# A change to a kernel

A Trainium2 kernel in Tile for eight cores. Each change is traced through the code before it is run; then its result is given, and at the end why.

## The inputs

From the reference program:

~~~python
D_MODEL = 2048
BATCH = 1
SEQ = 256
DEPTH = 1
MLA_HEADS = 16
MLA_Q_RANK = 512
MLA_KV_RANK = 256
MLA_NOPE_DIM = 128
MLA_ROPE_DIM = 64
MLA_V_DIM = 128
ROPE_THETA = 10000.0
SWA_Q_HEADS = 32
SWA_KV_HEADS = 4
SWA_HEAD_DIM = 64
SWA_GROUP = SWA_Q_HEADS // SWA_KV_HEADS
WINDOW = 128
BLOCK = 128
REL_BUCKETS = 32
REL_MAX_DIST = 128
D_FF = 5632
CONV_WIDTH = 3
N_BRANCHES = 2
EPS = 1e-6
MLA_WIDTH = MLA_HEADS * MLA_V_DIM
SWA_WIDTH = SWA_Q_HEADS * SWA_HEAD_DIM
SWA_KV_WIDTH = SWA_KV_HEADS * SWA_HEAD_DIM
IN_SPLITS = (MLA_Q_RANK, MLA_KV_RANK, MLA_ROPE_DIM, SWA_WIDTH, SWA_KV_WIDTH, SWA_KV_WIDTH, N_BRANCHES * D_MODEL)
IN_COLS = MLA_Q_RANK + MLA_KV_RANK + MLA_ROPE_DIM + SWA_WIDTH + 2 * SWA_KV_WIDTH + N_BRANCHES * D_MODEL
kernel_name = "hybrid_mla_swa_gated_convffn"
_drawn_inputs = setup_float32
def setup_float32(seed: int = 0) -> dict:
    key = jax.random.key(0)
    ks = jax.random.split(key, 24)
    L = DEPTH
    f32 = jnp.float32
    def w(k, shape, fan_in):
        return jax.random.normal(k, shape, f32) * fan_in ** -0.5
    def gain(k, shape):
        return 1.0 + 0.05 * jax.random.normal(k, shape, f32)
    return {
        "x": jax.random.normal(ks[0], (BATCH, SEQ, D_MODEL), f32),
        "norm_mix_pre": gain(ks[1], (L, D_MODEL)),
        "norm_mix_post": gain(ks[2], (L, D_MODEL)),
        "norm_ffn_pre": gain(ks[3], (L, D_MODEL)),
        "norm_ffn_post": gain(ks[4], (L, D_MODEL)),
        "w_in": w(ks[5], (L, D_MODEL, IN_COLS), D_MODEL),
        "mla_q_norm": gain(ks[6], (L, MLA_Q_RANK)),
        "mla_w_q_up": w(ks[7], (L, MLA_Q_RANK, MLA_HEADS * (MLA_NOPE_DIM + MLA_ROPE_DIM)), MLA_Q_RANK),
        "mla_kv_norm": gain(ks[8], (L, MLA_KV_RANK)),
        "mla_w_kv_up": w(ks[9], (L, MLA_KV_RANK, MLA_HEADS * (MLA_NOPE_DIM + MLA_V_DIM)), MLA_KV_RANK),
        "swa_sinks": jax.random.normal(ks[10], (L, SWA_Q_HEADS), f32),
        "rel_bias_table": 0.5 * jax.random.normal(ks[11], (REL_BUCKETS, SWA_Q_HEADS), f32),
        "w_o_mla": w(ks[12], (L, MLA_WIDTH, D_MODEL), MLA_WIDTH),
        "w_o_swa": w(ks[13], (L, SWA_WIDTH, D_MODEL), SWA_WIDTH),
        "w_out": w(ks[14], (L, D_MODEL, D_MODEL), D_MODEL),
        "ffn_w_up": w(ks[15], (L, D_MODEL, 2 * D_FF), D_MODEL),
        "ffn_conv_w": w(ks[16], (L, CONV_WIDTH, D_FF), CONV_WIDTH),
        "ffn_conv_b": 0.01 * jax.random.normal(ks[17], (L, D_FF), f32),
        "ffn_w_down": w(ks[18], (L, D_FF, D_MODEL), D_FF),
    }
def setup_float32(seed=0):
    import zlib
    import numpy as np
    out = dict(_drawn_inputs(seed))
    spreads = {}
    factors = {'ffn_conv_b': 8.0}
    for name, (base, spread) in spreads.items():
        noise = np.random.default_rng([zlib.crc32(name.encode()), seed]).standard_normal(out[name].shape)
        drawn = base * np.exp(spread * noise) if base else spread * noise
        out[name] = __import__('jax').numpy.asarray(drawn.astype(out[name].dtype))
    for name, factor in factors.items():
        out[name] = (out[name] * factor).astype(out[name].dtype)
    return out
def setup_inputs():
    return {k: jnp.asarray(v).astype(jnp.bfloat16) for k, v in setup_float32(0).items()}
~~~

## The kernel

This version passes the check below. Parts that the changes do not touch are left out, as marked.

~~~python
import math
import numpy as np
import ml_dtypes
import concourse.bass as bass
import concourse.tile as tile
from concourse import mybir
BF = mybir.dt.bfloat16
F32 = mybir.dt.float32
ALU = mybir.AluOpType
ACT = mybir.ActivationFunctionType
AX = mybir.AxisListType
ALL8 = ("core_a", "core_b", "hbm")
EPS = 1e-6
NEG = -1e30
def input_shard_spec():
    return {
        "mla_w_q_up": (None, None, ALL8),
        "mla_w_kv_up": (None, None, ALL8),
        "swa_sinks": (None, ALL8),
        "rel_bias_table": (None, ALL8),
        "w_o_mla": (None, None, ALL8),
        "w_o_swa": (None, None, ALL8),
# ... lines 23 to 27 left out
def _bucket(n):
    n = np.maximum(n, 0)
    large = 16 + (np.log(np.maximum(n, 1).astype(np.float32) / np.float32(16)) / np.float32(math.log(128 / 16)) * 16).astype(np.int32)
    large = np.minimum(large, 31)
    return np.where(n < 16, n, large)
# ... lines 33 to 35 left out
    anti = ident[::-1].copy()
    ones = np.ones((128, 128), np.float32)
    tri = np.where(p[None, :] <= p[:, None], 0.0, NEG).astype(np.float32)
    c1 = np.concatenate([ident, anti, ones, tri], axis=1)
# ... lines 40 to 72 left out
def kernel(tc, ins, outs):
    nc = tc.nc
    V, S, P, T = nc.vector, nc.scalar, nc.gpsimd, nc.tensor
    ET = mybir.EngineType
    out = outs[0]
    c1n, c2n, c3n, seln, hotn = _consts()
    c1d, c2d, c3d, seld, hotd = (
        nc.inline_tensor(a, name=n)
        for a, n in ((c1n, "kc1"), (c2n, "kc2"), (c3n, "kc3"), (seln, "ksel"), (hotn, "khot"))
    )
    from contextlib import ExitStack
    with ExitStack() as st:
        main = st.enter_context(tc.sbuf_pool(name="main", bufs=1))
# ... lines 86 to 90 left out
        def bank(nm, shape=(128, 512), dt=F32):
            return ps.tile(list(shape), dt, name=nm, tag="ps", bufs=6)
        def tbank(nm, shape):
            return ps.tile(list(shape), BF, name=nm, tag="tp", bufs=2)
        def mm(o, l, r, start, stop):
            T.matmul(o, l, r, start=start, stop=stop, skip_group_check=True)
        def after(dma, ev):
            tc.add_manual_dep(dma.ins, ev.ins.name,
                              mybir.DependencyInfo(mybir.DependencyClass.Sync, mybir.DependencyReason.DATA),
                              reason="load paced behind an exchange")
        chain = []
        def paced(d, depth=2):
            if len(chain) >= depth:
                after(d, chain[-depth])
            chain.append(d)
        c1 = main.tile([128, 128], BF, name="c1")
        c1r = main.tile([128, 384], BF, name="c1r")
        G1 = early.tile([16, 128], BF, name="G1")
        S.dma_start(out=c1[:], in_=c1d[:, 0:128])
        S.dma_start(out=G1[:], in_=ins["norm_mix_pre"][0].rearrange("(a b) -> a b", b=128))
        S.preload_act_table_set("natural_log_exp_and_others")
        warm = early.tile([128, 128], BF, name="warm")
        V.memset(warm[:], 0.0)
        ecol = main.tile([128, 5], F32, name="ecol")
        for i, v in enumerate((256 * EPS, 512 * EPS, 2048 * EPS, EPS, 1.0)):
            V.memset(ecol[:, i:i + 1], v)
        def rsq(dst, src, tmp, i, scale=1.0):
            q = slice(None) if dst.shape[0] == 128 else i[1]
            c = i if isinstance(i, int) else i[0]
            S.activation(tmp, src, ACT.Ln, bias=ecol[q, c:c + 1], scale=scale)
            S.activation(dst, tmp, ACT.Exp, scale=-0.5)
        selk = early.tile([128, 2, 2, 64], BF, name="selk")
        selv = early.tile([128, 2, 2, 128], BF, name="selv")
        kpad = early.tile([128, 2, 256], BF, name="kpad")
        krpad = early.tile([128, 2, 256], BF, name="krpad")
        x = ins["x"][0]
        ident = c1[:]
        anti, ones, tri = (c1r[:, 128 * i:128 * i + 128] for i in range(3))
        xn = [p0.tile([128, 2048], BF, name=f"xn{h}") for h in range(2)]
        relT = early.tile([33, 4], BF, name="relT")
        V.memset(relT[:], 1.0)
        hot = early.tile([33, 384], BF, name="hot")
        P.dma_start(out=hot[:], in_=hotd[:, :])
        P.dma_start(out=relT[0:32, :], in_=ins["rel_bias_table"][:, :])
        def load_x(h, g):
            paced(nc.sync.dma_start(out=xn[h][:, 1024 * g:1024 * g + 1024], in_=x[128 * h:128 * h + 128, 1024 * g:1024 * g + 1024]), 5)
# ... lines 137 to 141 left out
        wu = p0.tile([128, 16, 256], BF, name="wu")
# ... lines 143 to 145 left out
        wqs = early.tile([128, 16, 256], BF, name="wqs")
# ... lines 147 to 149 left out
        sel = early.tile([128, 2, 64], BF, name="sel")
        nc.sync.dma_start(out=sel[:], in_=seld[bass.ds(pid * 128, 128), :].rearrange("p (t d) -> p t d", t=2))
        wq = early.tile([128, 4, 384], BF, name="wq")
        wkv = early.tile([128, 2, 512], BF, name="wkv")
        xown = [main.tile([128, 256], BF, name=f"xown{h}") for h in range(2)]
        sink = early.tile([128, 4], BF, name="sink")
        S.dma_start(out=sink[:], in_=ins["swa_sinks"][0:1, :].to_broadcast([128, 4]))
        G2 = early.tile([24, 128], BF, name="G2")
        V.memset(G2[:], 0.0)
        GA = early.tile([6, 128], BF, name="GA")
        cw = ins["ffn_conv_w"][0]
        P.dma_start(out=GA[0:4, :], in_=ins["mla_q_norm"][0].rearrange("(a b) -> a b", b=128))
        P.dma_start(out=GA[4:6, :], in_=ins["mla_kv_norm"][0].rearrange("(a b) -> a b", b=128))
        crecv = [early.tile([128, 8, 2, 128], BF, name=f"crecv{h}") for h in range(2)]
        orecv_s = [early.tile([128, 8, 2, 128], BF, name=f"orecv_s{h}") for h in range(2)]
        orecv_m = [early.tile([128, 8, 2, 128], BF, name=f"orecv_m{h}") for h in range(2)]
        e3 = [[main.tile([128, 1024], BF, name=f"e3_{h}{j}") for j in range(2)] for h in range(2)]
        hrecv = [[main.tile([128, 8, 128], BF, name=f"hrecv{h}{c}") for c in range(2)] for h in range(2)]
# ... lines 168 to 174 left out
        def send(cc, sl, dst, src, **kw):
            i = sn[0]
            sn[0] += 1
            inc = cc.remote_dma_broadcast_einops(dst, src, remote_sem=sl[i], **kw)
            cc.wait_inc(sl[i], inc, acquire=[dst])
        for t in (selv, kpad, krpad):
            V.memset(t[:], 0.0)
        xTg = early.tile([128, 16, 256], BF, name="xTg")
        rxcol = early.tile([128, 2], F32, name="rxcol")
        ssx = early.tile([128, 2], F32, name="ssx")
        onesf = early.tile([128, 128], F32, name="onesf")
        V.memset(onesf[:], 1.0)
        junk = p0.tile([128, 2048], BF, name="junk")
        rxb = early.tile([128, 256], F32, name="rxb")
        cb = [bank(f"cb{h}", (128, 2, 128)) for h in range(2)]
        csend = [early.tile([128, 2, 128], BF, name=f"csend{h}") for h in range(2)]
        dgs = []
        def x_tile(h, g):
            tp = tbank(f"tpx{h}{g}", (128, 8, 128))
            for k in range(8):
                T.transpose(tp[:, k, :], xn[h][:, 1024 * g + 128 * k:1024 * g + 128 * k + 128], ident)
            V.tensor_tensor(xTg[:, 8 * g:8 * g + 8, 128 * h:128 * h + 128], tp[:],
                            GX[:, 8 * g:8 * g + 8].unsqueeze(2).to_broadcast([128, 8, 128]), op=ALU.mult)
        def c_part(h, g):
            for m in range(2):
                for k in range(4 * g, 4 * g + 4):
                    mm(cb[h][:, m, :], wu[:, k, 128 * m:128 * m + 128], xTg[:, k, 128 * h:128 * h + 128], m == 0 and k == 0, k == 15)
        def x_stat(h):
            S.activation(junk[:], xn[h][:], ACT.Square, accum_out=ssx[:, h:h + 1])
            rsq(rxcol[:, h:h + 1], ssx[:, h:h + 1], ssx[:, h:h + 1], 3, 1.0 / 2048)
            dg = early.tile([128, 128], F32, name=f"dg{h}")
            S.activation(dg[:], ident, ACT.Copy, scale=rxcol[:, h:h + 1])
            dgs.append(dg)
        def c_rb(h):
            rb = bank(f"rb{h}", (128, 128))
            mm(rb[:], onesf[:], dgs[h][:], True, True)
            S.copy(rxb[:, 128 * h:128 * h + 128], rb[:])
        def c_fin(h):
            hs = slice(128 * h, 128 * h + 128)
            ev = V.tensor_tensor(csend[h][:], cb[h][:], rxb[:, hs].unsqueeze(1).to_broadcast([128, 2, 128]), op=ALU.mult)
            send(cc1, sems, crecv[h][:], csend[h][:], repeat="R p t f -> S p R t f")
            return ev
        wb = bank("wb")
        for i in range(24):
            mm(wb[:, 0:128], warm[:], warm[:], True, True)
        tg = tbank("tg", (128, 16))
        T.transpose(tg[:], G1[:], ident[0:16, 0:16])
        GX = early.tile([128, 16], F32, name="GX")
        V.tensor_copy(GX[:], tg[:])
# ... lines 224 to 226 left out
        rps = bank("rps", (4, 384))
        mm(rps[:], relT[:], hot[:], True, True)
        rsb = early.tile([4, 384], BF, name="rsb")
        S.copy(rsb[:], rps[:])
        H = early.tile([128, 4, 256], BF, name="H")
        for hd in range(4):
            row = rsb[hd:hd + 1, 0:256]
            P.dma_start(out=H[:, hd], in_=bass.AP(row.tensor, row.offset, [row.ap[0], [1, 128], [1, 256]]))
        x_stat(1)
        x_tile(1, 0)
        c_part(0, 0)
        x_tile(1, 1)
        c_part(0, 1)
        c_part(0, 2)
        c_rb(0)
        c_part(1, 0)
        c_part(1, 1)
        c_part(1, 2)
        c_part(0, 3)
        c_rb(1)
        c_fin(0)
        c_part(1, 3)
        ev_c = c_fin(1)
        p0_cm.close()
        mid = st.enter_context(tc.sbuf_pool(name="mid", bufs=1, side="right", reuse_waits="tile"))
        pieces = ((0, 2, 0), (2, 5, 320))
        for j in range(3):
# ... lines 254 to 256 left out
        for i0, i1, f0 in pieces:
            P.dma_start(out=G2[15 + i0:15 + i1, :],
                        in_=ins["ffn_conv_b"][0, f0:f0 + 128 * (i1 - i0)].rearrange("(a b) -> a b", b=128))
        P.dma_start(out=G2[20:23, 0:64], in_=cw[:, 256:320])
        P.dma_start(out=G2[23:24, 0:64], in_=ins["ffn_conv_b"][:, 256:320])
        g4 = early.tile([8, 3, 256], BF, name="g4")
        for i, n in enumerate(("norm_mix_post", "norm_ffn_pre", "norm_ffn_post")):
            P.dma_start(out=g4[:, i], in_=ins[n][0].rearrange("(g f) -> g f", f=256))
        c2 = early.tile([128, 768], BF, name="c2")
        d = nc.sync.dma_start(out=wkv[:], in_=ins["mla_w_kv_up"][0].rearrange("(k p) c -> p k c", p=128))
# ... lines 267 to 269 left out
        wg = early.tile([128, 2, 16, 256], BF, name="wg")
        for b in (1, 0):
            if b == 0:
                paced(nc.sync.dma_start(out=wq[:], in_=ins["mla_w_q_up"][0].rearrange("(k p) c -> p k c", p=128)))
                nc.sync.dma_start(out=c2[:], in_=c2d[:, :])
            for k in range(0, 16, 8):
                paced(nc.sync.dma_start(out=wg[:, b, k:k + 8], in_=w_in[:, k:k + 8, bass.ds(pid * 256 + 3392 + 2048 * b, 256)]))
        c3 = main.tile([128, 496], BF, name="c3")
        nc.sync.dma_start(out=c3[:], in_=c3d[:, :])
        blk, oh = c3[:, 240:368], c3[0:8, 368:496]
        for h in range(2):
            nc.sync.dma_start(out=xown[h][:], in_=x[bass.ds(pid * 16 + 128 * h, 16), :].rearrange("a (g f) -> g a f", g=8))
        wo = early.tile([128, 2, 16, 256], BF, name="wo")
        wout = mid.tile([128, 2, 2048], BF, name="wout")
        wup = [main.tile([128, 16, 704], BF, name="wup0")]
        w_up = ins["ffn_w_up"][0].rearrange("(k p) c -> p k c", p=128)
        def load_wo(b, half, ev=None):
            n = "w_o_swa" if b else "w_o_mla"
            v = ins[n][0].rearrange("(k p) c -> p k c", p=128)
            k = 8 * half
            paced(nc.sync.dma_start(out=wo[:, b, k:k + 8], in_=v[:, k:k + 8]))
        def load_wout():
            v = ins["w_out"][0].rearrange("(m p) c -> p m c", p=128)
            for m in range(2):
                paced(nc.sync.dma_start(out=wout[:, m], in_=v[:, m]))
        def load_up(c, k0, k1, ev=None):
            n, f0 = (320, 0) if c == 0 else (384, 320)
            for b in range(2):
                d = nc.sync.dma_start(
                    out=wup[c][:, k0:k1, 384 * b:384 * b + n],
                    in_=w_up[:, k0:k1, bass.ds(pid * 704 + 5632 * b + f0, n)])
                if ev == "paced":
                    paced(d)
                elif ev is not None:
                    after(d, ev)
                    ev = None
        load_wo(1, 0)
        load_wo(1, 1)
        load_wo(0, 0)
        load_wo(0, 1)
        load_wout()
        load_up(0, 0, 4, "paced")
        for pd in range(2):
            V.tensor_copy(selk[:, :, pd], sel[:])
            V.tensor_copy(selv[:, :, pd, 64 * pd:64 * pd + 64], sel[:])
        nsink = early.tile([128, 4], F32, name="nsink")
        V.tensor_scalar(nsink[:], sink[:], -1.0, None, op0=ALU.mult)
        tga = tbank("tga", (128, 6))
        T.transpose(tga[:], GA[:], ident[0:6, 0:6])
        qb = bank("qb", (128, 2, 256))
        qs = early.tile([128, 2, 256], BF, name="qs")
        for kc in range(4):
            for m in range(2):
                for k in range(4 * kc, 4 * kc + 4):
                    mm(qb[:, m, :], wqs[:, k, 128 * m:128 * m + 128], xTg[:, k, :], m == 0 and k == 0, k == 15)
        gsc = early.tile([128, 6], F32, name="gsc")
        V.tensor_scalar(gsc[:, 0:4], tga[:, 0:4], math.sqrt(512.0 / 192.0), None, op0=ALU.mult)
        V.tensor_scalar(gsc[:, 4:6], tga[:, 4:6], 16.0, None, op0=ALU.mult)
        wqx = early.tile([128, 4, 2, 2, 64], BF, name="wqx")
        for m in range(2):
            V.scalar_tensor_tensor(qs[:, m], qb[:, m], 0.125, rxb[:], op0=ALU.mult, op1=ALU.mult)
        kpp = bank("kpp", (128, 256))
        vpp = bank("vpp", (128, 2, 256))
        cg = early.tile([128, 6, 256], BF, name="cg")
        sqc = early.tile([128, 6, 256], BF, name="sqc")
        cfl = [crecv[h][:, 0:3].rearrange("p r t f -> p (r t) f") for h in range(2)]
        for h in range(2):
            hs = slice(128 * h, 128 * h + 128)
            S.activation(sqc[:, 4:6, hs], cfl[h][:, 4:6], ACT.Square)
            V.tensor_tensor(sqc[:, 0:4, hs], cfl[h][:, 0:4], cfl[h][:, 0:4], op=ALU.mult)
            for k in (4, 5, 0, 1, 2, 3):
                V.tensor_scalar(cg[:, k, hs], cfl[h][:, k], gsc[:, k:k + 1], None, op0=ALU.mult)
        for h in range(2):
            hs = slice(128 * h, 128 * h + 128)
            for t in range(2):
                mm(kpp[:, hs], selk[:, t].rearrange("p a b -> p (a b)"), crecv[h][:, 4, t], t == 0, t == 1)
            for t in range(2):
                mm(vpp[:, h], crecv[h][:, 5, t], selv[:, t].rearrange("p a b -> p (a b)"), t == 0, t == 1)
        S.copy(kpad[0:64, 0], kpp[0:64])
        S.copy(kpad[64:128, 1], kpp[64:128])
        sw0 = bank("sw0", (128, 4, 128))
        for hd in range(4):
            mm(sw0[:, hd], anti, H[:, hd, 128:256], True, False)
            mm(sw0[:, hd], qs[:, hd // 2, 0:128], kpad[:, hd % 2, 0:128], False, True)
        ssb = bank("ssb", (128, 2, 256))
        for k in range(2):
            mm(ssb[:, 1], ones, sqc[:, 4 + k], k == 0, k == 1)
        for k in range(4):
            mm(ssb[:, 0], ones, sqc[:, k], k == 0, k == 3)
        rq = early.tile([128, 2, 256], BF, name="rq")
        lnt = early.tile([128, 2, 256], F32, name="lnt")
        rsq(rq[:, 1], ssb[:, 1], lnt[:, 1], 0)
        rsq(rq[:, 0], ssb[:, 0], lnt[:, 0], 1)
        vpad = early.tile([128, 2, 2, 128], BF, name="vpad")
        S.copy(vpad[:].rearrange("p k a b -> p k (a b)"), vpp[:])
        class Soft:
            def __init__(self, nm, sb, n, w, snk):
                self.nm, self.sb, self.n, self.w, self.snk = nm, sb, n, w, snk
                self.nmax = early.tile([128, n], F32, name=f"nm_{nm}")
                self.ssum = early.tile([128, n], F32, name=f"ss_{nm}")
                self.es = early.tile([128, n], F32, name=f"es_{nm}")
                self.pt = early.tile([128, n, w], BF, name=f"p_{nm}")
            def top(self):
                V.tensor_reduce(self.nmax[:], self.sb, axis=AX.X, op=ALU.max, negate=True)
                if self.snk is not None:
                    V.tensor_tensor(self.nmax[:], self.nmax[:], self.snk, op=ALU.min)
                    V.tensor_tensor(self.es[:], self.nmax[:], self.snk, op=ALU.subtract)
            def exps(self):
                for i in range(self.n):
                    S.activation(self.pt[:, i], self.sb[:, i], ACT.Exp, bias=self.nmax[:, i:i + 1], accum_out=self.ssum[:, i:i + 1])
                if self.snk is not None:
                    S.activation(self.es[:], self.es[:], ACT.Exp)
            def norm(self):
                if self.snk is not None:
                    V.tensor_tensor(self.ssum[:], self.ssum[:], self.es[:], op=ALU.add)
                V.reciprocal(self.ssum[:], self.ssum[:])
                for i in range(self.n):
                    V.tensor_scalar(self.pt[:, i], self.pt[:, i], self.ssum[:, i:i + 1], None, op0=ALU.mult)
            def tpose(self):
                n = self.n * self.w // 128
                self.tb = tbank(f"t_{self.nm}", (128, n, 128))
                pf = self.pt[:].rearrange("p a b -> p (a b)")
                for i in range(n):
                    T.transpose(self.tb[:, i], pf[:, 128 * i:128 * i + 128], ident)
                self.pT = early.tile([128, n, 128], BF, name=f"pT_{self.nm}")
            def evac(self, eng=None):
                if eng is S:
                    S.copy(self.pT[:], self.tb[:])
                else:
                    V.tensor_copy(self.pT[:], self.tb[:])
        gates = [main.tile([128, 4, 128], F32, name=f"gates{h}") for h in range(2)]
        gbank = {}
        def gate_part(h, b, kh):
            if kh == 0:
                gbank[h, b] = bank(f"gb{h}{b}", (128, 2, 128))
            for m in range(2):
                for k in range(8 * kh, 8 * kh + 8):
                    mm(gbank[h, b][:, m], wg[:, b, k, 128 * m:128 * m + 128], xTg[:, k, 128 * h:128 * h + 128], m == 0 and k == 0, k == 15)
        def gate_fin(h, b, step=None):
            g = gates[h][:, 2 * b:2 * b + 2]
            if step in (None, 0):
                V.tensor_tensor(g, gbank[h, b][:], rxb[:, 128 * h:128 * h + 128].unsqueeze(1).to_broadcast([128, 2, 128]), op=ALU.mult)
                V.tensor_scalar(g, g, -40.0, None, op0=ALU.max)
            if step in (None, 1):
                S.activation(g, g, ACT.Exp, scale=-1.0)
                S.activation(g, g, ACT.Ln, bias=ecol[:, 4:5])
                S.activation(g, g, ACT.Exp, scale=-1.0)
        gsw = [main.tile([128, 2, 128], F32, name=f"gsw{h}") for h in range(2)]
        msend = [main.tile([128, 2, 128], BF, name=f"msend{h}") for h in range(2)]
        def swa_out(h, m, fin=True):
            if m == 0:
                gbank["s"] = bank(f"swo{h}", (128, 2, 128))
            b = gbank["s"]
            for k in range(16):
                mm(b[:, m], wo[:, 1, k, 128 * m:128 * m + 128], orecv_s[h][:, k // 2, k % 2], k == 0, k == 15)
            if m and fin:
                swa_fin(h)
        def swa_fin(h):
            V.tensor_tensor(gsw[h][:], gbank["s"][:], gates[h][:, 2:4], op=ALU.mult)
        def mla_out(h, m):
            if m == 0:
                gbank["m"] = bank(f"mlo{h}", (128, 2, 128))
            b = gbank["m"]
            for k in range(16):
                mm(b[:, m], wo[:, 0, k, 128 * m:128 * m + 128], orecv_m[h][:, k // 2, k % 2], k == 0, k == 15)
            if m:
                mg = main.tile([128, 2, 128], F32, name="mg", bufs=2)
                V.tensor_tensor(mg[:], b[:], gates[h][:, 0:2], op=ALU.mult)
                V.tensor_tensor(msend[h][:], mg[:], gsw[h][:], op=ALU.add)
        w0 = Soft("w0", sw0[:], 4, 128, nsink[:])
        w0.top()
        cn = early.tile([128, 6, 256], BF, name="cn")
        for a, b, i in ((4, 6, 1), (0, 4, 0)):
            V.tensor_tensor(cn[:, a:b], cg[:, a:b], rq[:, i].unsqueeze(1).to_broadcast([128, b - a, 256]), op=ALU.mult)
        w0.exps()
        gate_part(0, 1, 0)
        kpsum = bank("kpsum", (128, 2, 256))
        for hd in range(2):
            for k in range(2):
                mm(kpsum[:, hd], wkv[:, k, 256 * hd:256 * hd + 128], cn[:, 4 + k], k == 0, k == 1)
        kn = early.tile([128, 2, 256], BF, name="kn")
        S.copy(kn[:], kpsum[:])
        krp = bank("krp", (128, 2, 256))
        for h in range(2):
            hs = slice(128 * h, 128 * h + 128)
            mm(krp[:, 0, hs], dup, crecv[h][:, 3, 0], h == 0, True)
            mm(krp[:, 1, hs], dupp, crecv[h][:, 3, 0], False, True)
        gate_part(0, 1, 1)
        wqv = wq[:].rearrange("p k (h c) -> p k h c", h=2)
# ... lines 459 to 461 left out
        kt = early.tile([128, 2, 256], F32, name="kt")
# ... lines 463 to 471 left out
        for hd in range(2):
            for k in range(4):
                mm(qps[:, hd], wq[:, k, 192 * hd:192 * hd + 128], cn[:, k], k == 0, k == 3)
        qt = early.tile([128, 2, 256], F32, name="qt")
        V.tensor_tensor(qt[:], qrp[:], c2[:, 0:512].rearrange("p (a b) -> p a b", a=2), op=ALU.mult)
        qr = early.tile([128, 256], BF, name="qr")
        V.tensor_tensor(qr[:], qt[:, 0], qt[:, 1], op=ALU.add)
        qn = early.tile([128, 2, 256], BF, name="qn")
# ... lines 480 to 483 left out
        for hd in range(2):
# ... lines 485 to 492 left out
        osw = [early.tile([128, 2, 128], BF, name=f"osw{h}") for h in range(2)]
        omla = [early.tile([128, 2, 128], BF, name=f"omla{h}") for h in range(2)]
# ... lines 495 to 503 left out
        ev = S.copy(osw[0][:], ob[:])
        send(cc1, sems, orecv_s[0][:], osw[0][:], repeat="R p t f -> S p R t f")
        vm = early.tile([128, 2, 256], BF, name="vm")
# ... lines 507 to 519 left out
        for hd in range(2):
            mm(ob[:, hd], vm[:, 0, 128 * hd:128 * hd + 128], m0s.pT[:, hd], True, True)
        ev = S.copy(omla[0][:], ob[:])
# ... lines 523 to 527 left out
        m1 = bank("m1", (128, 2, 256))
        for hd in range(2):
            mm(m1[:, hd], qn[:, hd, 128:256], kn[:, hd, :], True, False)
            mm(m1[:, hd], qr[:, 128:256], krpad[:, hd, :], False, False)
            mm(m1[:, hd, 128:256], ident, tri, False, True)
        m1s = Soft("m1", m1[:], 2, 256, None)
        gate_part(1, 1, 0)
        w1[0].norm()
        m1s.top()
# ... lines 537 to 539 left out
        w1[1].norm()
        gate_fin(0, 1)
        swa_out(0, 0)
        w1[1].tpose()
        w1[1].evac()
        gate_fin(0, 0)
        m1s.norm()
        swa_out(0, 1)
        def mix_out(h, jj):
            yt = mid.tile([128, 1024], BF, name="yt", bufs=3)
            for c0, c1_, eng in ((0, 512, V), (512, 768, V), (768, 1024, S)) if jj else ((0, 512, V), (512, 1024, S)):
                b = bank(f"y{h}{jj}{c0}", (128, c1_ - c0))
                for m in range(2):
                    mm(b[:], msend[h][:, m], wout[:, m, 1024 * jj + c0:1024 * jj + c1_], m == 0, m == 1)
                ev = (S.copy if eng is S else V.tensor_copy)(yt[:, c0:c1_], b[:])
            send(cc1, sems, e3[h][jj][:], yt[:], rearrange="R (S a) c -> S (R a) c")
            return ev
        gt3 = main.tile([128, 3, 256], BF, name="gt3")
        blkf = main.tile([128, 128], F32, name="blkf")
        GT = main.tile([128, 24], F32, name="GT")
        def prep_rows():
            tg2 = tbank("tg2", (128, 24))
            T.transpose(tg2[:], G2[:], ident[0:24, 0:24])
            V.tensor_copy(GT[:], tg2[:])
            V.tensor_copy(blkf[:], blk)
            b = bank("g4a", (128, 2, 256))
            for i in range(2):
                mm(b[:, i], oh, g4[:, i], True, True)
            S.copy(gt3[:, 0:2], b[:])
            b = bank("g4b", (128, 256))
            mm(b[:], oh, g4[:, 2], True, True)
            S.copy(gt3[:, 2], b[:])
        x1 = [mid.tile([128, 256], F32, name=f"x1{h}") for h in range(2)]
        xg = [mid.tile([128, 256], F32, name=f"xg{h}") for h in range(2)]
        zg = [mid.tile([128, 256], F32, name=f"zg{h}") for h in range(2)]
        zq = mid.tile([128, 256], BF, name="zq")
        st3 = [main.tile([128, 9], F32, name=f"st3{h}") for h in range(2)]
        h2 = [mid.tile([128, 256], BF, name=f"h2{h}") for h in range(2)]
        def reduce_rows(zb, pieces, last):
            for g, t in pieces:
                mm(zb[:], c3[:, 112 - 16 * g:240 - 16 * g], t, g == 0, g == 7)
        def row_rstd(h, i):
            sb3 = bank(f"sb3{h}{i}", (128, 1))
            mm(sb3[:], blkf[:], st3[h][:, i:i + 1], True, True)
            rsq(st3[h][:, i + 1:i + 2], sb3[:], st3[h][:, i + 2:i + 3], 3, 1.0 / 2048)
            return st3[h][:, i + 1:i + 2]
        def chain0(h, jj):
            if jj == 0:
                gbank["z"] = bank(f"zm{h}", (128, 256))
            reduce_rows(gbank["z"], [(4 * jj + i, e3[h][jj][:, 256 * i:256 * i + 256]) for i in range(4)], None)
        def chain1(h):
            zb = gbank["z"]
            S.activation(zq[:], zb[:], ACT.Square, accum_out=st3[h][:, 0:1])
            V.tensor_tensor(zg[h][:], zb[:], gt3[:, 0], op=ALU.mult)
        def chain2(h):
            r = row_rstd(h, 0)
            V.scalar_tensor_tensor(x1[h][:], zg[h][:], r, xown[h][:], op0=ALU.mult, op1=ALU.add)
            S.activation(zq[:], x1[h][:], ACT.Square, accum_out=st3[h][:, 3:4])
            V.tensor_tensor(xg[h][:], x1[h][:], gt3[:, 1], op=ALU.mult)
        def chain3(h):
            r = row_rstd(h, 3)
            V.tensor_scalar(h2[h][:], xg[h][:], r, None, op0=ALU.mult)
        def chain4(h):
            tb = tbank(f"th{h}", (128, 2, 128))
            for c in range(2):
                T.transpose(tb[:, c], h2[h][:, 128 * c:128 * c + 128], ident)
            hs_ = main.tile([128, 2, 128], BF, name="hsend", bufs=2)
            ev = S.copy(hs_[:], tb[:])
            for c in range(2):
                send(cc1, sems, hrecv[h][c][:], hs_[:, c], repeat="R p f -> S p R f")
            return ev
# ... lines 611 to 613 left out
        for pr in range(2):
            for e in range(2):
                for kb in range(2):
                    mm(ob[:, pr], vpad[:, kb, e], w1[pr].pT[:, 2 * e + kb], e == 0 and kb == 0, e == 1 and kb == 1)
        S.copy(osw[1][:], ob[:])
        send(cc1, sems, orecv_s[1][:], osw[1][:], repeat="R p t f -> S p R t f")
        m1s.tpose()
        m1s.evac(S)
        mix_out(0, 0)
        ev = mix_out(0, 1)
        load_up(0, 4, 8, ev)
        load_up(0, 8, 16)
        ob = bank("om1", (128, 2, 128))
        for hd in range(2):
            for kb in range(2):
                mm(ob[:, hd], vm[:, kb, 128 * hd:128 * hd + 128], m1s.pT[:, 2 * hd + kb], kb == 0, kb == 1)
        S.copy(omla[1][:], ob[:])
        send(cc1, sems, orecv_m[1][:], omla[1][:], repeat="R p t f -> S p R t f")
        prep_rows()
        gate_part(1, 1, 1)
        gate_fin(1, 1)
        chain0(0, 0)
        gate_part(1, 0, 0)
        chain0(0, 1)
        chain1(0)
        gate_part(1, 0, 1)
        gate_fin(1, 0, 0)
        chain2(0)
        gate_fin(1, 0, 1)
        swa_out(1, 0)
        chain3(0)
        swa_out(1, 1)
        chain4(0)
        mla_out(1, 0)
        mla_out(1, 1)
        mix_out(1, 0)
        ev1 = mix_out(1, 1)
        for k in range(0, 16, 8):
            P.tensor_copy(wup[0][:, k:k + 8, 320:384], wup[0][:, k:k + 8, 640:704])
        early_cm.close()
        late = st.enter_context(tc.sbuf_pool(name="late", bufs=1, reuse_waits="tile"))
        wup.append(late.tile([128, 16, 768], BF, name="wup1"))
        load_up(1, 0, 4, ev1)
# ... lines 657 to 659 left out
        apad = late.tile([128, 6, 258], F32, name="apad")
        V.memset(apad[:, :, 0:2], 0.0)
        gt = late.tile([128, 6, 256], BF, name="gt")
        V.memset(gt[64:128, 5], 0.0)
        bt = late.tile([64, 2, 128], BF, name="bt")
        def up_cols(i, b):
            if i == 5:
                return wup[0][:, :, 256:384]
            c, o = (0, 128 * i) if i < 2 else (1, 128 * i - 256)
            return wup[c][:, :, 384 * b + o:384 * b + o + 128]
        def up_mm(h, i, ub, ks, bs=None):
            hv_ = [hrecv[h][c][:].rearrange("p r (g a) -> p r g a", g=8) for c in range(2)]
            for b in bs or range(2 if i < 5 else 1):
                w = up_cols(i, b)
                for k in ks:
                    mm(ub[:, b].rearrange("p (r a) -> p r a", r=8), w[:, k], hv_[k % 2][:, :, k // 2, :], b == 0 and k == ks[0] == 0, k == 15)
        def up_act(h, i, ub):
            n = 128 if i < 5 else 64
            hs = slice(128 * h, 128 * h + 128)
            w0 = [GT[0:n, 5 * j + i:5 * j + i + 1] if i < 5 else GT[0:64, 20 + j:21 + j] for j in range(3)]
            bcol = GT[0:n, 15 + i:16 + i] if i < 5 else GT[0:64, 23:24]
            S.copy(apad[0:n, i, 2 + 128 * h:130 + 128 * h], ub[0:n, 0])
            if i == 5:
                S.copy(bt[:, h], ub[64:128, 0])
                bsrc = bt[:, h]
            else:
                bsrc = ub[:, 1]
            ca = late.tile([128, 128], F32, name="ca", bufs=3)
            V.tensor_scalar(ca[0:n], apad[0:n, i, 128 * h:128 * h + 128], w0[0], bcol, op0=ALU.mult, op1=ALU.add)
            for j in (1, 2):
                V.scalar_tensor_tensor(ca[0:n], apad[0:n, i, 128 * h + j:128 * h + j + 128], w0[j], ca[0:n], op0=ALU.mult, op1=ALU.add)
            ge = late.tile([128, 128], BF, name="ge", bufs=3)
            g_ = S.activation(ge[0:n], ca[0:n], ACT.Gelu_apprx_tanh)
            V.tensor_tensor(gt[0:n, i, hs], ge[0:n], bsrc, op=ALU.mult)
            return g_
        KORD = list(range(0, 16, 2)) + list(range(1, 16, 2))
        def up_tile(h, i):
            ub = bank(f"ub{h}{i}", (128, 2, 128))
            up_mm(h, i, ub, KORD)
            return up_act(h, i, ub)
        wdn = late.tile([128, 6, 2048], BF, name="wdn")
        P.memset(wdn[64:128, 5], 0.0)
        wd = ins["ffn_w_down"][0]
        wrow = (0, 128, 320, 448, 576, 256)
        ubA = bank("ubA", (128, 4, 128))
# ... lines 705 to 714 left out
        for q in range(4):
            for i in (2, 3, 4):
# ... lines 717 to 719 left out
                if (q, i) == (1, 2):
                    ev = chain4(1)
                    up_act(0, 0, ubA[:, 0:2])
                    up_act(0, 1, ubA[:, 2:4])
                    up_act(0, 5, ubB)
        for i in range(6):
            n = 128 if i < 5 else 64
            d = nc.sync.dma_start(out=wdn[0:n, i], in_=wd[wrow[i]:wrow[i] + n, :])
            if i == 0:
                after(d, ev)
        for i in (2, 3, 4):
            up_act(0, i, ubs[i - 2])
        for i in (0, 1, 5, 2, 3, 4):
            g_ = up_tile(1, i)
        S.preload_act_table_set("natural_log_exp_and_others")
        e5 = [[late.tile([128, n], BF, name=f"e5_{h}{j}") for j, n in enumerate(((1024, 1024), (1024, 512, 512))[h])] for h in range(2)]
        gath = [late.tile([128, 2048], BF, name=f"gath{h}") for h in range(2)]
        cc1_cm.close()
# ... lines 738 to 743 left out
        oo = [late.tile([128, 256], BF, name=f"oo{h}") for h in range(2)]
        def down_mm(h, j, mid_=None):
            db = bank(f"db{h}{j}")
            for i in range(6):
                mm(db[:], gt[:, i, 128 * h:128 * h + 128], wdn[:, i, 512 * j:512 * j + 512], i == 0, i == 5)
                if i == 2 and mid_:
                    mid_()
            return db
        def down_pair(h, jj, m0_=None, m1_=None):
            yt = late.tile([128, 1024], BF, name="yt2", bufs=2)
            db = down_mm(h, 2 * jj, m0_)
            S.copy(yt[:, 0:512], db[:])
            db = down_mm(h, 2 * jj + 1, m1_)
            V.tensor_copy(yt[:, 512:1024], db[:])
            send(cc2, sm, e5[h][jj][:], yt[:], rearrange="R (S a) c -> S (R a) c")
        def down_one(h, j, i, m_=None):
            yt = late.tile([128, 512], BF, name="yt1", bufs=2)
            for q in range(2):
                db = bank(f"db{h}{j}{q}", (128, 256))
                for i_ in range(6):
                    mm(db[:], gt[:, i_, 128 * h:128 * h + 128], wdn[:, i_, 512 * j + 256 * q:512 * j + 256 * q + 256], i_ == 0, i_ == 5)
                if q:
                    ev = S.copy(yt[:, 256:512], db[:])
                else:
                    V.tensor_copy(yt[:, 0:256], db[:])
                    if m_:
                        m_()
            send(cc2, sm, e5[h][i][:], yt[:], rearrange="R (S a) c -> S (R a) c")
            return ev
        def tail_sum(h, i, g0):
            if i == 0:
                gbank["f"] = bank(f"zf{h}", (128, 256))
            t = e5[h][i]
            reduce_rows(gbank["f"], [(g0 + q, t[:, 256 * q:256 * q + 256]) for q in range(t.shape[1] // 256)], None)
        def tail1(h):
            zb = gbank["f"]
            S.activation(zq[:], zb[:], ACT.Square, accum_out=st3[h][:, 6:7])
            V.tensor_tensor(zg[h][:], zb[:], gt3[:, 2], op=ALU.mult)
        def tail2(h):
            r = row_rstd(h, 6)
            V.scalar_tensor_tensor(oo[h][:], zg[h][:], r, x1[h][:], op0=ALU.mult, op1=ALU.add)
            send(cc2, sm, gath[h][:], oo[h][:], repeat="R (g a) f -> S (R a) (g f)", sizes={"g": 8})
        def store(h, ev=None):
            for q, eng in ((0, nc.sync), (1, nc.scalar if h else nc.sync)):
                d = eng.dma_start(out=out[0, 128 * h:128 * h + 128, 1024 * q:1024 * q + 1024], in_=gath[h][:, 1024 * q:1024 * q + 1024])
                if ev is not None:
                    after(d, ev)
        down_pair(0, 0)
        down_pair(0, 1)
        def sum_end():
            tail_sum(0, 1, 4)
            tail1(0)
        down_pair(1, 0, lambda: tail_sum(0, 0, 0), sum_end)
        down_one(1, 2, 1, lambda: tail2(0))
        ev = down_one(1, 3, 2, lambda: tail_sum(1, 0, 0))
        store(0, ev)
        tail_sum(1, 1, 4)
        tail_sum(1, 2, 6)
        tail1(1)
        tail2(1)
        store(1)
~~~

## The check

Each version is built for the chip and then run in the instruction-level simulator with its race detector on. The run must end, and the outputs must be finite and agree with the reference within bounds. A version can fail by a data race, a semaphore race, a deadlock, NaN or inf, wrong values, a read of memory that it has not written, or a refusal by the build. The simulator fills memory that was never written with NaN and refuses most reads of bytes that still belong to an earlier tile. Tile gives a tile its slot at its first write; tiles of one tag take their slots in the order in which the code first writes them, while other ready work may be reordered; a deadlock over slots is found when the kernel is built.

## Change 1, to the kernel above

~~~diff
--- before.py
+++ after.py
@@ -106,8 +106,8 @@
         c1 = main.tile([128, 128], BF, name="c1")
         c1r = main.tile([128, 384], BF, name="c1r")
         G1 = early.tile([16, 128], BF, name="G1")
-        S.dma_start(out=c1[:], in_=c1d[:, 0:128])
-        S.dma_start(out=G1[:], in_=ins["norm_mix_pre"][0].rearrange("(a b) -> a b", b=128))
+        nc.sync.dma_start(out=c1[:], in_=c1d[:, 0:128])
+        nc.sync.dma_start(out=G1[:], in_=ins["norm_mix_pre"][0].rearrange("(a b) -> a b", b=128))
         S.preload_act_table_set("natural_log_exp_and_others")
         warm = early.tile([128, 128], BF, name="warm")
         V.memset(warm[:], 0.0)
@@ -215,7 +215,7 @@
             send(cc1, sems, crecv[h][:], csend[h][:], repeat="R p t f -> S p R t f")
             return ev
         wb = bank("wb")
-        for i in range(24):
+        for i in range(30):
             mm(wb[:, 0:128], warm[:], warm[:], True, True)
         tg = tbank("tg", (128, 16))
         T.transpose(tg[:], G1[:], ident[0:16, 0:16])
@@ -238,13 +238,13 @@
         x_tile(1, 1)
         c_part(0, 1)
         c_part(0, 2)
+        c_part(1, 0)
         c_rb(0)
-        c_part(1, 0)
         c_part(1, 1)
+        c_part(0, 3)
+        c_fin(0)
+        c_rb(1)
         c_part(1, 2)
-        c_part(0, 3)
-        c_rb(1)
-        c_fin(0)
         c_part(1, 3)
         ev_c = c_fin(1)
         p0_cm.close()
@@ -286,8 +286,8 @@
         def load_wo(b, half, ev=None):
             n = "w_o_swa" if b else "w_o_mla"
             v = ins[n][0].rearrange("(k p) c -> p k c", p=128)
-            k = 8 * half
-            paced(nc.sync.dma_start(out=wo[:, b, k:k + 8], in_=v[:, k:k + 8]))
+            for k in (8 * half, 8 * half + 4):
+                paced(nc.sync.dma_start(out=wo[:, b, k:k + 4], in_=v[:, k:k + 4]))
         def load_wout():
             v = ins["w_out"][0].rearrange("(m p) c -> p m c", p=128)
             for m in range(2):
@@ -326,8 +326,6 @@
         V.tensor_scalar(gsc[:, 0:4], tga[:, 0:4], math.sqrt(512.0 / 192.0), None, op0=ALU.mult)
         V.tensor_scalar(gsc[:, 4:6], tga[:, 4:6], 16.0, None, op0=ALU.mult)
         wqx = early.tile([128, 4, 2, 2, 64], BF, name="wqx")
-        for m in range(2):
-            V.scalar_tensor_tensor(qs[:, m], qb[:, m], 0.125, rxb[:], op0=ALU.mult, op1=ALU.mult)
         kpp = bank("kpp", (128, 256))
         vpp = bank("vpp", (128, 2, 256))
         cg = early.tile([128, 6, 256], BF, name="cg")
@@ -337,6 +335,9 @@
             hs = slice(128 * h, 128 * h + 128)
             S.activation(sqc[:, 4:6, hs], cfl[h][:, 4:6], ACT.Square)
             V.tensor_tensor(sqc[:, 0:4, hs], cfl[h][:, 0:4], cfl[h][:, 0:4], op=ALU.mult)
+            if h:
+                for m in range(2):
+                    V.scalar_tensor_tensor(qs[:, m], qb[:, m], 0.125, rxb[:], op0=ALU.mult, op1=ALU.mult)
             for k in (4, 5, 0, 1, 2, 3):
                 V.tensor_scalar(cg[:, k, hs], cfl[h][:, k], gsc[:, k:k + 1], None, op0=ALU.mult)
         for h in range(2):
@@ -347,15 +348,15 @@
                 mm(vpp[:, h], crecv[h][:, 5, t], selv[:, t].rearrange("p a b -> p (a b)"), t == 0, t == 1)
         S.copy(kpad[0:64, 0], kpp[0:64])
         S.copy(kpad[64:128, 1], kpp[64:128])
-        sw0 = bank("sw0", (128, 4, 128))
-        for hd in range(4):
-            mm(sw0[:, hd], anti, H[:, hd, 128:256], True, False)
-            mm(sw0[:, hd], qs[:, hd // 2, 0:128], kpad[:, hd % 2, 0:128], False, True)
         ssb = bank("ssb", (128, 2, 256))
         for k in range(2):
             mm(ssb[:, 1], ones, sqc[:, 4 + k], k == 0, k == 1)
         for k in range(4):
             mm(ssb[:, 0], ones, sqc[:, k], k == 0, k == 3)
+        sw0 = bank("sw0", (128, 4, 128))
+        for hd in range(4):
+            mm(sw0[:, hd], anti, H[:, hd, 128:256], True, False)
+            mm(sw0[:, hd], qs[:, hd // 2, 0:128], kpad[:, hd % 2, 0:128], False, True)
         rq = early.tile([128, 2, 256], BF, name="rq")
         lnt = early.tile([128, 2, 256], F32, name="lnt")
         rsq(rq[:, 1], ssb[:, 1], lnt[:, 1], 0)
@@ -427,15 +428,12 @@
         def swa_fin(h):
             V.tensor_tensor(gsw[h][:], gbank["s"][:], gates[h][:, 2:4], op=ALU.mult)
         def mla_out(h, m):
-            if m == 0:
-                gbank["m"] = bank(f"mlo{h}", (128, 2, 128))
-            b = gbank["m"]
+            b = bank(f"mlo{h}{m}", (128, 128))
             for k in range(16):
-                mm(b[:, m], wo[:, 0, k, 128 * m:128 * m + 128], orecv_m[h][:, k // 2, k % 2], k == 0, k == 15)
-            if m:
-                mg = main.tile([128, 2, 128], F32, name="mg", bufs=2)
-                V.tensor_tensor(mg[:], b[:], gates[h][:, 0:2], op=ALU.mult)
-                V.tensor_tensor(msend[h][:], mg[:], gsw[h][:], op=ALU.add)
+                mm(b[:], wo[:, 0, k, 128 * m:128 * m + 128], orecv_m[h][:, k // 2, k % 2], k == 0, k == 15)
+            mg = main.tile([128, 128], F32, name="mg", bufs=2)
+            V.tensor_tensor(mg[:], b[:], gates[h][:, m], op=ALU.mult)
+            V.tensor_tensor(msend[h][:, m], mg[:], gsw[h][:, m], op=ALU.add)
         w0 = Soft("w0", sw0[:], 4, 128, nsink[:])
         w0.top()
         cn = early.tile([128, 6, 256], BF, name="cn")
@@ -540,6 +538,7 @@
         w1[1].norm()
         gate_fin(0, 1)
         swa_out(0, 0)
+        gate_part(1, 1, 1)
         w1[1].tpose()
         w1[1].evac()
         gate_fin(0, 0)
@@ -547,10 +546,13 @@
         swa_out(0, 1)
         def mix_out(h, jj):
             yt = mid.tile([128, 1024], BF, name="yt", bufs=3)
-            for c0, c1_, eng in ((0, 512, V), (512, 768, V), (768, 1024, S)) if jj else ((0, 512, V), (512, 1024, S)):
-                b = bank(f"y{h}{jj}{c0}", (128, c1_ - c0))
-                for m in range(2):
-                    mm(b[:], msend[h][:, m], wout[:, m, 1024 * jj + c0:1024 * jj + c1_], m == 0, m == 1)
+            cols = ((0, 512, V), (512, 768, V), (768, 1024, S)) if jj else ((0, 512, V), (512, 1024, S))
+            bs = [bank(f"y{h}{jj}{c0}", (128, c1_ - c0)) for c0, c1_, _ in cols]
+            for ms in ((0, 1),) if jj else ((0,), (1,)):
+                for b, (c0, c1_, _) in zip(bs, cols):
+                    for m in ms:
+                        mm(b[:], msend[h][:, m], wout[:, m, 1024 * jj + c0:1024 * jj + c1_], m == 0, m == 1)
+            for b, (c0, c1_, eng) in zip(bs, cols):
                 ev = (S.copy if eng is S else V.tensor_copy)(yt[:, c0:c1_], b[:])
             send(cc1, sems, e3[h][jj][:], yt[:], rearrange="R (S a) c -> S (R a) c")
             return ev
@@ -565,10 +567,10 @@
             b = bank("g4a", (128, 2, 256))
             for i in range(2):
                 mm(b[:, i], oh, g4[:, i], True, True)
-            S.copy(gt3[:, 0:2], b[:])
+            S.mul(gt3[:, 0:2], b[:], math.sqrt(2048.0))
             b = bank("g4b", (128, 256))
             mm(b[:], oh, g4[:, 2], True, True)
-            S.copy(gt3[:, 2], b[:])
+            S.mul(gt3[:, 2], b[:], math.sqrt(2048.0))
         x1 = [mid.tile([128, 256], F32, name=f"x1{h}") for h in range(2)]
         xg = [mid.tile([128, 256], F32, name=f"xg{h}") for h in range(2)]
         zg = [mid.tile([128, 256], F32, name=f"zg{h}") for h in range(2)]
@@ -581,7 +583,7 @@
         def row_rstd(h, i):
             sb3 = bank(f"sb3{h}{i}", (128, 1))
             mm(sb3[:], blkf[:], st3[h][:, i:i + 1], True, True)
-            rsq(st3[h][:, i + 1:i + 2], sb3[:], st3[h][:, i + 2:i + 3], 3, 1.0 / 2048)
+            P.tensor_scalar(st3[h][:, i + 1:i + 2], sb3[:], 2048.0 * EPS, -0.5, op0=ALU.add, op1=ALU.pow)
             return st3[h][:, i + 1:i + 2]
         def chain0(h, jj):
             if jj == 0:
@@ -630,21 +632,20 @@
         S.copy(omla[1][:], ob[:])
         send(cc1, sems, orecv_m[1][:], omla[1][:], repeat="R p t f -> S p R t f")
         prep_rows()
-        gate_part(1, 1, 1)
+        gate_part(1, 0, 0)
         gate_fin(1, 1)
         chain0(0, 0)
-        gate_part(1, 0, 0)
+        gate_part(1, 0, 1)
+        gate_fin(1, 0)
+        S.preload_act_table_set("gelu_apprx_tanh_and_others")
         chain0(0, 1)
         chain1(0)
-        gate_part(1, 0, 1)
-        gate_fin(1, 0, 0)
+        swa_out(1, 0)
         chain2(0)
-        gate_fin(1, 0, 1)
-        swa_out(1, 0)
+        swa_out(1, 1)
         chain3(0)
-        swa_out(1, 1)
+        mla_out(1, 0)
         chain4(0)
-        mla_out(1, 0)
         mla_out(1, 1)
         mix_out(1, 0)
         ev1 = mix_out(1, 1)
@@ -673,9 +674,16 @@
                 w = up_cols(i, b)
                 for k in ks:
                     mm(ub[:, b].rearrange("p (r a) -> p r a", r=8), w[:, k], hv_[k % 2][:, :, k // 2, :], b == 0 and k == ks[0] == 0, k == 15)
+        pend = []
+        def up_flush(ev=None):
+            h, i, ca, bsrc, n = pend.pop()
+            ge = late.tile([128, 128], BF, name="ge", bufs=3)
+            S.activation(ge[0:n], ca[0:n], ACT.Gelu_apprx_tanh)
+            if ev is not None:
+                ev()
+            V.tensor_tensor(gt[0:n, i, 128 * h:128 * h + 128], ge[0:n], bsrc, op=ALU.mult)
         def up_act(h, i, ub):
             n = 128 if i < 5 else 64
-            hs = slice(128 * h, 128 * h + 128)
             w0 = [GT[0:n, 5 * j + i:5 * j + i + 1] if i < 5 else GT[0:64, 20 + j:21 + j] for j in range(3)]
             bcol = GT[0:n, 15 + i:16 + i] if i < 5 else GT[0:64, 23:24]
             S.copy(apad[0:n, i, 2 + 128 * h:130 + 128 * h], ub[0:n, 0])
@@ -685,18 +693,20 @@
             else:
                 bsrc = ub[:, 1]
             ca = late.tile([128, 128], F32, name="ca", bufs=3)
-            V.tensor_scalar(ca[0:n], apad[0:n, i, 128 * h:128 * h + 128], w0[0], bcol, op0=ALU.mult, op1=ALU.add)
-            for j in (1, 2):
-                V.scalar_tensor_tensor(ca[0:n], apad[0:n, i, 128 * h + j:128 * h + j + 128], w0[j], ca[0:n], op0=ALU.mult, op1=ALU.add)
-            ge = late.tile([128, 128], BF, name="ge", bufs=3)
-            g_ = S.activation(ge[0:n], ca[0:n], ACT.Gelu_apprx_tanh)
-            V.tensor_tensor(gt[0:n, i, hs], ge[0:n], bsrc, op=ALU.mult)
-            return g_
+            S.activation(ca[0:n], apad[0:n, i, 128 * h:128 * h + 128], ACT.Identity, bias=bcol, scale=w0[0])
+            def conv():
+                for j in (1, 2):
+                    V.scalar_tensor_tensor(ca[0:n], apad[0:n, i, 128 * h + j:128 * h + j + 128], w0[j], ca[0:n], op0=ALU.mult, op1=ALU.add)
+            if pend:
+                up_flush(conv)
+            else:
+                conv()
+            pend.append((h, i, ca, bsrc, n))
         KORD = list(range(0, 16, 2)) + list(range(1, 16, 2))
         def up_tile(h, i):
             ub = bank(f"ub{h}{i}", (128, 2, 128))
             up_mm(h, i, ub, KORD)
-            return up_act(h, i, ub)
+            up_act(h, i, ub)
         wdn = late.tile([128, 6, 2048], BF, name="wdn")
         P.memset(wdn[64:128, 5], 0.0)
         wd = ins["ffn_w_down"][0]
@@ -730,8 +740,8 @@
         for i in (2, 3, 4):
             up_act(0, i, ubs[i - 2])
         for i in (0, 1, 5, 2, 3, 4):
-            g_ = up_tile(1, i)
-        S.preload_act_table_set("natural_log_exp_and_others")
+            up_tile(1, i)
+        up_flush()
         e5 = [[late.tile([128, n], BF, name=f"e5_{h}{j}") for j, n in enumerate(((1024, 1024), (1024, 512, 512))[h])] for h in range(2)]
         gath = [late.tile([128, 2048], BF, name=f"gath{h}") for h in range(2)]
         cc1_cm.close()
@@ -790,10 +800,9 @@
                     after(d, ev)
         down_pair(0, 0)
         down_pair(0, 1)
-        def sum_end():
-            tail_sum(0, 1, 4)
-            tail1(0)
-        down_pair(1, 0, lambda: tail_sum(0, 0, 0), sum_end)
+        down_pair(1, 0, lambda: tail_sum(0, 0, 0))
+        tail_sum(0, 1, 4)
+        tail1(0)
         down_one(1, 2, 1, lambda: tail2(0))
         ev = down_one(1, 3, 2, lambda: tail_sum(1, 0, 0))
         store(0, ev)
~~~

### Trace

1. The hunks in order.
   - `c1` and `G1` loads move from the `S` queue to `nc.sync`.
   - Warm-up loop runs 30 times instead of 24, in bank `wb`.
   - `c_part`, `c_rb`, `c_fin` are reordered: banks `cb0`, `cb1`, `rb0`, `rb1`, tile `rxb`, first exchange.
   - `load_wo` issues two DMAs of 4 k-slices each, changing the `chain` pacing.
   - The `qs` evacuation of `qb` moves into the `h` loop at h = 1.
   - `ssb` is written before `sw0` (tag `ps`).
   - `mla_out` takes one bank per m and a `mg` of [128, 128].
   - `gate_part(1, 1, 1)` moves up after `swa_out(0, 0)`.
   - `mix_out` takes all its banks first, and for jj = 0 runs m outside.
   - `gt3` gains a factor sqrt(2048).
   - `row_rstd` replaces Ln/Exp on `S` by `P.tensor_scalar` on `sb3`.
   - The tail of half 1 is reordered and a gelu table preload is added.
   - `up_act` delays the gelu and product by one tile through `pend`; the first tap moves to `S`.
   - `sum_end` is unrolled after `down_pair(1, 0, ...)`.

2. The loads of `c1` and `G1`. Their readers include `T.transpose(tg[:], G1[:], ident[0:16, 0:16])` and the x transposes. The tiles, shapes and sources are unchanged; Tile derives the waits from tile accesses, whichever queue issues. Both are plain copies, which the sync queue takes. Closed.

3. Warm-up. `mm(wb[:, 0:128], warm[:], warm[:], True, True)` starts afresh each trip; trips 1, 15 and 30 write the same 128 columns, and nobody shown reads `wb`. Closed.

4. The C reorder. Does any `c_fin` lack its inputs? `c_fin(0)` reads `cb[0]`, whose k runs 0..3, 4..7, 8..11, then 12..15 in `c_part(0, 3)`, directly in front of it, and `rxb[:, 0:128]` from `c_rb(0)`. `c_fin(1)` reads `cb[1]` after parts 0, 1, 2, 3, and `rxb[:, 128:256]` from `c_rb(1)`. The start flag is at m = 0, k = 0 only, once per bank, and `cb0` and `cb1` are different banks, so interleaving clears nothing. The sends remain h = 0 then h = 1, so `sems` indices match. Closed by the order of the calls.

5. `load_wo`. For half 0, k is 0 and 4; for half 1, 8 and 12; each DMA covers 4 slices, so all 16 are covered. `paced` adds each to `chain` and waits on the load two back, always an earlier one, so no cycle arises. Closed.

6. `qs` move. Writers: at h = 1, m = 0 and 1 write both halves of `qs` from `qb` and `rxb`. First reader: `qs[:, hd // 2, 0:128]` in the `sw0` loop, later. Does keeping `qb` longer jam tag `ps`? Between lie `kpp` and `vpp`, then `ssb`, `sw0`: five live with `qb`, six buffers. `qb`'s reader waits for data from `crecv` only on the in-order Vector queue, and no later bank is needed for that. Closed.

7. `mla_out`. m = 0 writes bank `mlo{h}0`, multiplies by `gates[h][:, 0]`, adds `gsw[h][:, 0]`; m = 1 likewise. The old `gates[h][:, 0:2]` gives the same values. `gsw[1]` comes from `swa_out(1, 1)`, which precedes `mla_out(1, 0)` in the new order. `gates[1][:, 0:2]` come from `gate_fin(1, 0)`, earlier. Closed.

8. Gates. `gate_part(1, 1, 0)` opens `gbank[1, 1]`; the moved kh = 1 part follows it and ends with k = 15; `gate_fin(1, 1)` is later. For b = 0, parts 0 and 1 precede `gate_fin(1, 0)`, whose step None does both stages. The table preload follows these Exp/Ln uses. Closed.

9. `mix_out`. jj = 0: banks y0 and y512; ms (0,) writes both with start, ms (1,) adds with stop. jj = 1: three banks, each start then stop. Groups sit in distinct banks, so the zero region of one never touches another. One call takes at most three of the six slots. Closed.

10. Normalisation arithmetic. The old rstd is (s/2048 + EPS)^-0.5. The new one is (s + 2048·EPS)^-0.5, which is the old divided by sqrt(2048). `gt3` rows 0, 1 and 2 all carry sqrt(2048), and they enter `zg` (0 and 2) and `xg` (1) exactly once each. The products agree, and the square sums in `chain1`, `chain2` and `tail1` use `zb` or `x1`, not `gt3`. Values close.

11. The operand of that instruction. The line is `P.tensor_scalar(st3[h][:, i + 1:i + 2], sb3[:], 2048.0 * EPS, -0.5, op0=ALU.add, op1=ALU.pow)`, with `P` bound to `nc.gpsimd`. Where does `sb3` lie? `sb3 = bank(f"sb3{h}{i}", (128, 1))`, and `bank` takes a tile of `ps` with tag "ps". The pool's opening line is left out, yet `mm(sb3[:], blkf[:], ...)` makes it a matmul output, and TensorE has PSUM as its only write target. So `sb3` is in PSUM. The Trainium skill's PSUM page states that GpSimd has no PSUM port and that any GpSimd operation with a PSUM operand fails the compiler back end's verifier. The engine is named explicitly, so no automatic choice can move it to another engine. `row_rstd` is called by `chain2`, `chain3` and `tail2` for both halves: the illegal operand occurs six times. This is not closed; it leads to a refusal.

12. The conv pipeline. First `up_act(0, 0)` with empty `pend`: Identity tap, taps 1 and 2, push. The next call flushes: gelu of the previous `ca`, this call's conv, then the previous product. The last is popped by `up_flush()` after the loop. Two `ca` tiles are live of three buffers. Tap 0 reads `apad` columns 0..127 for h = 0, of which 0 and 1 are memset and the rest just copied; for h = 1, columns 128..255, written by both halves' copies. A pending `ub[:, 1]` holds its bank one tile longer: after half 0's `ubs[2]`, only that and the new `ub10` are needed. Closed on the printed lines.

13. `sum_end`. `tail_sum(0, 1, 4)` still follows `tail_sum(0, 0, 0)`, and `tail1(0)` precedes `tail2(0)`. `gbank["f"]` is reassigned only at `tail_sum(1, 0, 0)`, afterwards. Closed.

14. Weighing. The reordered work, the delayed gelu and the rescaled gains hold on the printed lines. The one fault is the GpSimd read of a PSUM tile in `row_rstd`; it depends on no schedule and is met before any run. The forecast is that the build refuses the kernel on that operand.

Verdict before the run: the build refuses it (chance of passing: 3 in 100).

### Result

The version was refused by the build.

~~~text
AssertionError: tensor_scalar on nc.gpsimd: op0=add and op1=pow must each be one of bypass, add, subtract, mult, max, min, is_equal, is_gt, is_ge, is_le, is_lt, the Pool engine's TENSOR_SCALAR op set (neuron-cc: NCC_IXCG966 "Instruction engine check failed (Pool)"; a bit-vector op pair is a Vector-engine-only form there, NCC_IBIR766). not_equal and the bit-vector ops run on nc.vector.tensor_scalar; divide, pow, mod and abs_max on neither engine's tensor_scalar
~~~

## Trying a fix

The message rejects `op1=pow` on `nc.gpsimd`; `add` is in its list. The line is `P.tensor_scalar(..., sb3[:], 2048.0 * EPS, -0.5, op0=ALU.add, op1=ALU.pow)`, which the change put in `row_rstd`. Step 11 named that line for another fault, its PSUM operand, which the message does not reach. The message also bars `pow` on `nc.vector`, so changing the engine is no cure. A repair must read PSUM and give (s + 2048·EPS)^-0.5, because `gt3` now carries sqrt(2048). `rsq` on ScalarE with column 2 of `ecol`, 2048·EPS, and scale 1 does. Ln and Exp thus return, so the gelu preload belongs behind `chain4(1)`, after the mixing norms, and the dropped natural-log preload behind the last gelu. No other printed line uses `pow`.

~~~diff
--- before.py
+++ after.py
@@ -584,5 +584,5 @@
             sb3 = bank(f"sb3{h}{i}", (128, 1))
             mm(sb3[:], blkf[:], st3[h][:, i:i + 1], True, True)
-            P.tensor_scalar(st3[h][:, i + 1:i + 2], sb3[:], 2048.0 * EPS, -0.5, op0=ALU.add, op1=ALU.pow)
+            rsq(st3[h][:, i + 1:i + 2], sb3[:], st3[h][:, i + 2:i + 3], 2)
             return st3[h][:, i + 1:i + 2]
         def chain0(h, jj):
@@ -638,5 +638,4 @@
         gate_part(1, 0, 1)
         gate_fin(1, 0)
-        S.preload_act_table_set("gelu_apprx_tanh_and_others")
         chain0(0, 1)
         chain1(0)
@@ -730,4 +729,5 @@
                 if (q, i) == (1, 2):
                     ev = chain4(1)
+                    S.preload_act_table_set("gelu_apprx_tanh_and_others")
                     up_act(0, 0, ubA[:, 0:2])
                     up_act(0, 1, ubA[:, 2:4])
@@ -743,4 +743,5 @@
             up_tile(1, i)
         up_flush()
+        S.preload_act_table_set("natural_log_exp_and_others")
         e5 = [[late.tile([128, n], BF, name=f"e5_{h}{j}") for j, n in enumerate(((1024, 1024), (1024, 512, 512))[h])] for h in range(2)]
         gath = [late.tile([128, 2048], BF, name=f"gath{h}") for h in range(2)]
~~~

ScalarE may read PSUM and both functions are already used here, so the refusal and the PSUM operand go together. The scratch column `i + 2` reaches at most 8 of the nine in `st3`, and the factors sqrt(2048) and 1/sqrt(2048) cancel. The six `ps` slots see the same readers in the same order. What remains is a second fault hidden so far: the delayed gelu, the reordered tail, or a left-out line that uses the dropped `g_`. A pass is likelier than not. Chance of passing: 80 in 100.

The patched version passed the check.

The run confirms that the kernel builds and passes with these lines; it was not run on a chip. The patch cures the fault, but gives up the rstd off ScalarE and the gelu preload ahead of `chain0(0, 1)`. "see the same readers" is false: `sb3` goes from GpSimd to ScalarE. The scale could instead go back to its old form, `rsq` with the `EPS` column and 1/2048 and no factor on `gt3`; the scale alone, with the `pow` line kept, would not lift the refusal. The gelu preload was not tested alone.

## Why change 1 failed

The rule that decides comes from the message: each operation of a GpSimd `tensor_scalar` must be in the Pool engine's set, and that is asserted when the instruction is built, whatever the schedule. Before the change `row_rstd` went through `rsq`, whose Ln and Exp are activations on ScalarE, an engine that can also read `sb3` in PSUM; no Pool operation was involved.

On a chip. The build refuses this version, so no program exists and nothing reaches a chip.

The trace in hindsight. The refusal was forecast at the right instruction but for another rule. Step 11 decided it through the PSUM operand `sb3`; it quotes `op1=ALU.pow` and never tests it against the engine's operations. Whether the PSUM operand would have been refused next was not run. Its count of six calls fits `chain2`, `chain3` and `tail2` with two halves each, though the calls `chain2(1)` and `chain3(1)` are not printed.

Step 14's "The one fault is the GpSimd read of a PSUM tile" is false: the line holds two, and the reported one is `pow`. The patched version has neither. It keeps the factor sqrt(2048) on `gt3`, so its pass bears out step 10's arithmetic within the check's bounds. Step 6's count holds: `qb`, `kpp`, `vpp`, `ssb` and `sw0` are five. Step 12 leans on left-out lines around `ubs`.

To carry over. When a change moves arithmetic to a GpSimd `tensor_scalar`, check each of `op0` and `op1` against that engine's operation set as well as the memory of every operand: here `pow` and a PSUM input were both illegal in one line.
